# A change to a kernel

A Trainium2 kernel in Tile. Each change is traced through the code before it is run; then its result is given, and at the end why.

## The inputs

From the reference program:

~~~python
D_MODEL = 1024
BATCH = 1
SEQ = 256
DEPTH = 2
GRID_W = 64
CTX_LEN = 256
HEAD_DIM = 64
ROPE_THETA = 10000.0
A_HEADS = 8
A_KV_HEADS = 2
Q_BLOCK = 128
NA_HEADS = 8
NA_WIN_R = 8
NA_WIN_C = 16
ML_HEADS = 4
ML_HEAD_DIM = 128
ML_CHUNK = 64
N_BRANCH = 3
BRANCH_W = 512
N_GROUPS = 4
EXPERTS_PER_GROUP = 8
N_EXPERTS = N_GROUPS * EXPERTS_PER_GROUP
TOP_K = 2
D_EXPERT = 256
EPS = 1e-6
NEG_INF = -1e30
IN_SPLITS = (
    A_HEADS * HEAD_DIM, A_KV_HEADS * HEAD_DIM, A_KV_HEADS * HEAD_DIM,
    NA_HEADS * HEAD_DIM, NA_HEADS * HEAD_DIM, NA_HEADS * HEAD_DIM,
    ML_HEADS * ML_HEAD_DIM, ML_HEADS * ML_HEAD_DIM, ML_HEADS * ML_HEAD_DIM, ML_HEADS * ML_HEAD_DIM,
    2 * 2 * ML_HEADS,
    N_BRANCH * D_MODEL,
)
IN_WIDTH = sum(IN_SPLITS)
kernel_name = 'hybrid_gqa_natten_mlstm_hmoe_dit'
_drawn_inputs = setup_inputs
def setup_inputs(seed: int = 0) -> dict:
    key = jax.random.key(seed)
    ks = jax.random.split(key, 24)
    f32 = jnp.float32
    nrm = lambda k, shape, s: jax.random.normal(k, shape, f32) * s
    b_ml_i = nrm(ks[11], (DEPTH, 2, ML_HEADS), 0.1)
    b_ml_f = 3.0 + 3.0 * jax.random.uniform(ks[12], (DEPTH, 2, ML_HEADS), f32)
    return {
        'x': nrm(ks[0], (BATCH, SEQ, D_MODEL), 1.0),
        'c': nrm(ks[1], (BATCH, D_MODEL), 1.0),
        'ctx': nrm(ks[2], (BATCH, CTX_LEN, D_MODEL), 1.0),
        'c_ctx': nrm(ks[3], (D_MODEL,), 1.0),
        'w_mod': nrm(ks[4], (DEPTH, D_MODEL, 6 * D_MODEL), 0.5 * D_MODEL ** -0.5),
        'b_mod': nrm(ks[5], (DEPTH, 6 * D_MODEL), 0.02),
        'g_norm': 1.0 + nrm(ks[6], (DEPTH, 2, D_MODEL), 0.02),
        'w_in': nrm(ks[7], (DEPTH, D_MODEL, IN_WIDTH), D_MODEL ** -0.5),
        'b_merge': nrm(ks[8], (DEPTH, N_BRANCH, D_MODEL), 0.02),
        'g_qk': 1.0 + nrm(ks[9], (DEPTH, 4, HEAD_DIM), 0.02),
        'rpb': nrm(ks[10], (DEPTH, NA_HEADS, 2 * NA_WIN_R - 1, 2 * NA_WIN_C - 1), 0.1),
        'b_mlstm': jnp.stack([b_ml_i, b_ml_f], axis=2),
        'g_ml': 1.0 + nrm(ks[13], (DEPTH, ML_HEADS * ML_HEAD_DIM), 0.02),
        'w_branch': nrm(ks[14], (DEPTH, N_BRANCH, BRANCH_W, D_MODEL), BRANCH_W ** -0.5),
        'w_out': nrm(ks[15], (DEPTH, D_MODEL, D_MODEL), D_MODEL ** -0.5),
        'w_group': nrm(ks[16], (DEPTH, D_MODEL, N_GROUPS), D_MODEL ** -0.5),
        'b_group': nrm(ks[17], (DEPTH, N_GROUPS), 0.01),
        'w_router': nrm(ks[18], (DEPTH, D_MODEL, N_EXPERTS), D_MODEL ** -0.5),
        'b_router': nrm(ks[19], (DEPTH, N_EXPERTS), 0.01),
        'w_gate_up': nrm(ks[20], (DEPTH, N_EXPERTS, D_MODEL, 2 * D_EXPERT), D_MODEL ** -0.5),
        'w_down': nrm(ks[21], (DEPTH, N_EXPERTS, D_EXPERT, D_MODEL), D_EXPERT ** -0.5),
    }
def setup_inputs(seed=0):
    import zlib
    import numpy as np
    out = dict(_drawn_inputs(seed))
    spreads = {}
    factors = {'g_norm': 3.071,
     'b_merge': 8.0,
     'g_qk': 8.0,
     'rpb': 8.0,
     'g_ml': 8.0,
     'b_group': 8.0,
     'b_router': 7.69}
    for name, (base, spread) in spreads.items():
        noise = np.random.default_rng([zlib.crc32(name.encode()), seed]).standard_normal(out[name].shape)
        drawn = base * np.exp(spread * noise) if base else spread * noise
        out[name] = jnp.asarray(drawn.astype(out[name].dtype))
    for name, factor in factors.items():
        out[name] = (out[name] * factor).astype(out[name].dtype)
    return out
~~~

## The kernel

This version passes the check below. Parts that the changes do not touch are left out, as marked.

~~~python
from contextlib import ExitStack
import numpy as np
import concourse.bass as bass
import concourse.tile as tile
from concourse import mybir
from concourse._compat import with_exitstack
from concourse.masks import make_identity
F32 = mybir.dt.float32
F32R = mybir.dt.float32r
BF16 = mybir.dt.bfloat16
I32 = mybir.dt.int32
AF = mybir.ActivationFunctionType
ALU = mybir.AluOpType
AX = mybir.AxisListType
PSUM = bass.MemoryType.PSUM
DEPTH = 2
D = 1024
LAT = 256
CTX = 256
N = LAT + CTX
KT = D // 128
EPS = 1e-6
# ... lines 23 to 29 stand in the diff
    def __init__(self, tiles, per):
        self.tiles, self.per = tiles, per
    def __getitem__(self, k):
        return self.tiles[k // self.per][:, k % self.per]
@with_exitstack
def tile_backbone(ctx: ExitStack, tc: tile.TileContext, T, out):
    nc = tc.nc
    const = ctx.enter_context(tc.tile_pool(name="const", bufs=1))
    slab = ctx.enter_context(tc.tile_pool(name="slab", bufs=1))
    wp = ctx.enter_context(tc.tile_pool(name="wp", bufs=1))
    tp = ctx.enter_context(tc.tile_pool(name="tp", bufs=1))
    ps = ctx.enter_context(tc.tile_pool(name="ps", bufs=1, space=PSUM))
    cnt = [0]
# ... lines 43 to 49 stand in the diff
        t = slab.tile([128, 2048], dtype, tag=tag, name=nm(tag), bufs=SB[tag])
        v = t[:, :n]
        if len(shape) == 2:
            v = v.rearrange("p (a b) -> p a b", b=shape[1])
        elif len(shape) == 3:
            v = v.rearrange("p (a b c) -> p a b c", b=shape[1], c=shape[2])
        return v
    def t2(shape, dtype=F32, tag="t2", bufs=4):
        return tp.tile([128] + list(shape), dtype, tag=tag, name=nm(tag), bufs=bufs)
    def bank(tag, bufs):
        return ps.tile([128, 512], F32, tag=tag, name=nm(tag), bufs=bufs)
    def pmm():
        return bank("mm", 4)
    def pat():
        return bank("at", 2)
    def ptr():
        return bank("tr", 1)
    def transposed(dst, src, use=None):
        dst, src = (x if isinstance(x, list) else [x] for x in (dst, src))
        q, c = ptr(), 0
        n = dst[0].shape[1]
        for x in src:
            for i in range(n):
                nc.tensor.transpose(q[:, c:c + 128], x[:, 128 * i:128 * i + 128], ident)
# ... lines 74 to 78 left out
    def pao():
        return bank("ao", 1)
    def a2(shape, dtype=F32):
        return t2(shape, dtype, tag="a2", bufs=4)
    stream = ["p"]
    def small(shape, dtype=F32, tag=None, bufs=1):
        n = int(np.prod(shape))
        w = max(n, 8)
        if tag is None:
            if n <= 8:
                tag, bufs, w = "s1" + stream[0], (12 if stream[0] == "p" else 2), 8
            else:
                tag, bufs, w = "sm" + stream[0], (7 if stream[0] == "p" else 4), 32
        t = tp.tile([128, w], dtype, tag=tag, name=nm(tag), bufs=bufs)
        v = t[:, :n]
        if len(shape) == 2:
            v = v.rearrange("p (a b) -> p a b", b=shape[1])
        elif len(shape) == 3:
            v = v.rearrange("p (a b c) -> p a b c", b=shape[1], c=shape[2])
        return v
    ctile = {}
    def cst(name, shape, dtype=F32):
# ... lines 101 to 103 left out
    ident = cst("ident", [128])
    make_identity(nc, ident)
    ones = cst("ones", [8])
    nc.vector.memset(ones, 1.0)
    def load(name, shape, src, eng=None):
        t = cst(name, shape)
        (eng or nc.gpsimd).dma_start(t, src)
        return t
    cT = load("cT", [KT, 2], T["cT"], nc.sync)
    bmod = load("bmod", [DEPTH, 48], T["bmod"], nc.sync)
    gnorm = load("gnorm", [DEPTH, 2, KT], T["gnorm"], nc.sync)
    X = [None]
    def load_x(src, tag, nt, eng=nc.scalar):
        X[0] = slabs(tag, nt)
        n = X[0].per
        for i, t in enumerate(X[0].tiles):
            eng.dma_start(t, src[:, n * i:n * i + n, :nt])
    bmerge = load("bmerge", [DEPTH, 3, KT], T["bmerge"])
    gml = load("gml", [DEPTH, 4], T["gml"])
    gqkT = load("gqkT", [DEPTH, 4], T["gqkT"])
    bml = load("bml", [DEPTH, 16], T["bml"].partition_broadcast(128))
    cmask = load("cmask", [64], T["cmask"])
    mmask = cst("mmask", [2, 2, 256], BF16)
    nc.gpsimd.dma_start(mmask, T["mmask"])
    tri = t2([4, 128], tag="t2")
# ... lines 129 to 135 stand in the diff
        out=before, in0=iota8.unsqueeze(1).to_broadcast([128, 8, 8]), in1=iota8.unsqueeze(2).to_broadcast([128, 8, 8]),
        op=ALU.is_lt)
    iota32 = load("iota32", [32], T["iota32"])
    iotap = load("iotap", [1], T["iotap"])
    id32 = cst("id32", [32], F32R)
    nc.vector.tensor_copy(id32, tri[:, 2, 0:32])
    tribs = cst("tribs", [128], BF16)
    nc.vector.tensor_copy(tribs, tri[:, 3])
    onesb = cst("onesb", [128], BF16)
    nc.vector.memset(onesb, 1.0)
    powm = cst("powm", [8])
    nc.vector.memset(powm, -0.5)
    hbm = cst("hbm", [DEPTH, 3, KT])
    nc.vector.tensor_scalar(hbm, bmerge, 0.5, None, op0=ALU.mult)
    hgml = cst("hgml", [DEPTH, 4])
# ... lines 151 to 153 left out
    th = small([KT, 2])
    nc.scalar.activation(th, cT, AF.Tanh, bias=0.0, scale=0.5)
    c2 = small([KT, 2])
    nc.vector.scalar_tensor_tensor(c2, th, 1.0, cT, op0=ALU.add, op1=ALU.mult)
    nc.vector.tensor_scalar(cpad[:, 0:16].rearrange("p (k v) -> p k v", v=2), c2, 0.5, None, op0=ALU.mult)
    WB = 3
    def wraw(src, shape):
        t = wp.tile([128, 2048], F32, tag="wraw", name=nm("wraw"), bufs=WB)
        v = t[:, :shape[0] * shape[1]].rearrange("p (a b) -> p a b", b=shape[1])
        nc.sync.dma_start(v, src)
        return v
# ... lines 165 to 171 left out
        for src in pieces:
            hi = wp.tile([128, 1024], F32R, tag="whi", name=nm("whi"), bufs=3)
            lo = wp.tile([128, 1024], F32R, tag="wlo", name=nm("wlo"), bufs=3)
# ... lines 175 to 182 left out
    modT = [cst(f"modT{l}", [48, 2]) for l in range(DEPTH)]
# ... lines 184 to 187 left out
        for kk in range(2):
# ... lines 189 to 198 left out
        nc.vector.tensor_reduce(dst, view, axis=AX.X, op=ALU.add)
# ... lines 200 to 204 left out
        for _ in range(n):
            if len(mods) > stop:
                mod_chunk(*mods.pop(0), acc)
    class Stats:
        def __init__(self, nt, split=True):
# ... lines 210 to 224 left out
        def cols(self, p):
# ... lines 226 to 247 left out
    def norm_scale(l, which, ks):
        part = 0 if which == 0 else 3
# ... lines 250 to 256 left out
    def modulate(l, which, k, A, dst, xk, r, nt):
        part = 0 if which == 0 else 3
        xn = a2([512])
        (nc.gpsimd if k % 2 else nc.vector).tensor_tensor(out=xn[:, :nt], in0=xk[:, :nt], in1=r[:, :nt], op=ALU.mult)
        for v_ in range(nt // 256):
# ... lines 262 to 276 left out
    def slabs(tag, nq, dtype=F32):
        per = 2048 // nq
        return Slabs([s8(tag, [per, nq], dtype) for _ in range(KT // per)], per)
    def split_psum(hi, lo, p):
        nc.scalar.copy(hi, p)
        nc.vector.tensor_sub(lo, p, hi.bitcast(F32))
    def prep(src):
        return wsplit(wraw(src, [KT, 256]), [KT, 256])
    def mixers(l, need_ctx, xsrc, stats):
# ... lines 286 to 288 left out
        def scaled(ks, A=None):
# ... lines 290 to 296 left out
        def shifted(ks, A=None):
# ... lines 298 to 328 left out
        if l == 0:
# ... lines 330 to 342 left out
                nc.sync.dma_start(x.tiles[i // 2][:, 2 * (i % 2):2 * (i % 2) + 2], T["xT"][:, 2 * i:2 * i + 2])
            wm = {4: mod_w(4, "h")}
            w0 = wraw(win[12], [KT, 256])
# ... lines 346 to 399 left out
        def proj_t(src, ntt, wid=256):
# ... lines 401 to 417 left out
        def proj_f(src, nt, use, hh=hh, hl=hl):
# ... lines 419 to 461 left out
        def to_T(parts, H, dst, gain, lat_gain):
            for p in range(H // 2):
                q = pmm()
                for t in range(2 * len(parts)):
                    src = parts[t // 2][:, t % 2, 2 * p:2 * p + 2, :].rearrange("p h d -> p (h d)")
# ... lines 467 to 487 left out
        def attention(qT, kTv, vof, bias, yh, yl):
            def part(p, o, lat):
                k0, nkt = (0, 4) if lat else (2, 2)
                q0, nk = 128 * k0, 128 * nkt
                for qt in range(2):
                    PT = tp.tile([128, 2, 4, 128], F32, tag="PT", name=nm("PT"), bufs=PTB)
                    q = slice(q0 + 128 * qt, q0 + 128 * qt + 128)
                    S = [pat()[:, :nk] for _ in range(2)]
# ... lines 496 to 505 left out
                    if lat:
                        P = [a2([512]) for _ in range(2)]
                    else:
                        P = a2([512])
                        P = [P[:, 0:256], P[:, 256:512]]
# ... lines 511 to 542 left out
        def merge(br, yh, yl, G=None):
            for c in range(4):
                wb = wsplit(wraw(T["wbr"][l, br, c], [4, 256]), [4, 256])
                def branch(i, g):
                    f = 2 * c + i
                    bp = pmm()
                    cc = slice(128 * i, 128 * i + 128)
# ... lines 550 to 607 left out
        nc.scalar.activation(ab, ab, AF.Exp, bias=0.0, scale=-1.0)
        nc.scalar.activation(ab, ab, AF.Ln, bias=1.0, scale=1.0)
# ... lines 610 to 642 left out
        def gate_rows(h):
            nG[h] = tp.tile([128, 2, 512], F32, tag="PT", name=nm("nG"), bufs=PTB)
            for d in range(2):
                gp = pao()
# ... lines 647 to 655 left out
        def scan_tiles(h, lat):
# ... lines 657 to 659 left out
            W = s8(("y", "y", "mg")[unit[0] % 3], [2, 2, 512])
# ... lines 661 to 678 left out
            for j in range(2):
                t = tb + j
                S = pat() if lat else Sb[:, 256 * j:256 * j + 256]
# ... lines 682 to 694 left out
            for j in range(2):
                P = W[:, j, 0, :nk]
# ... lines 697 to 780 left out
        def bias(p, qt):
# ... lines 782 to 792 left out
        w0 = []
# ... lines 794 to 798 left out
        load_x(xsrc, "qkv", nq)
        xT = X[0]
        mh = slabs("h", nq, F32R)
        ml = slabs("h", nq, F32R)
        for k in range(KT):
            nc.scalar.activation(mh[k][:, :nq], merged[0][k][:, :nq], AF.Copy, scale=0.5)
# ... lines 805 to 808 left out
        for c in range(4):
            wh, wl = wsplit(w0[c], [KT, 256]) if c < len(w0) else prep(T["wout"][l, c])
            for i in range(2):
                f = 2 * c + i
                p = pmm()
                cc = slice(128 * i, 128 * i + 128)
                for k in range(KT):
                    mm3(p[:, :nq], wh[k][:, cc], wl[k][:, cc], mh[k][:, :nq], ml[k][:, :nq], k == 0, k == KT - 1)
                for v_ in range(nq // 256):
                    s = slice(256 * v_, 256 * v_ + 256)
                    nc.vector.scalar_tensor_tensor(
                        xT[f][:, s], p[:, s], modT[l][:, 16 + f, v_:v_ + 1], xT[f][:, s], op0=ALU.mult, op1=ALU.add)
                st.step(xT[f])
                rt.step(xT[f], f)
# ... lines 823 to 867 stand in the diff
            mt = tp.tile([128, 4, 256], F32, tag="PT", name=nm("mt"), bufs=PTB).rearrange("p a b -> p (a b)")
            w = mt[:, 0:288].rearrange("p (k e) -> p k e", e=36)
            nc.gpsimd.dma_start(w, T["wr"][l])
            br = mt[:, 936:972]
            nc.gpsimd.dma_start(br, T["br"][l].partition_broadcast(128))
            self.lg = mt[:, 0:144].rearrange("p (t e) -> p t e", e=36)
            self.A = norm_scale(l, 1, slice(0, KT))
            self.c = mt[:, 864:936].rearrange("p (v e) -> p v e", e=36)
            self.wA = []
            cp = pat()
            for v_ in range(nt // 256):
                wa = mt[:, 288 * (v_ + 1):288 * (v_ + 2)].rearrange("p (k e) -> p k e", e=36)
                nc.vector.tensor_tensor(
                    out=wa, in0=w, in1=self.A[:, :, v_:v_ + 1].to_broadcast([128, KT, 36]), op=ALU.mult)
                self.wA.append(wa)
                for k in range(KT):
                    nc.tensor.matmul(
                        cp[:, 36 * v_:36 * v_ + 36], lhsT=modT[l][:, 24 + k, v_:v_ + 1].to_broadcast([128, 128]),
                        rhs=w[:, k], start=(k == 0), stop=(k == KT - 1))
                nc.vector.tensor_tensor(out=self.c[:, v_], in0=cp[:, 36 * v_:36 * v_ + 36], in1=br, op=ALU.add)
# ... lines 888 to 893 left out
        def finish(self, st):
            ntt = self.nt // 128
            r = self.r = st.cols(self.ps[:, 256:256 + 2 * ntt])
            lg = self.lg[:, :ntt]
            nc.vector.tensor_tensor(
                out=lg, in0=self.ps[:, :36 * ntt].rearrange("p (t e) -> p t e", e=36),
                in1=r.unsqueeze(2).to_broadcast([128, ntt, 36]), op=ALU.mult)
            for v_ in range(self.nt // 256):
                c = slice(2 * v_, 2 * v_ + 2)
                nc.vector.tensor_tensor(
                    out=lg[:, c], in0=lg[:, c], in1=self.c[:, v_:v_ + 1].to_broadcast([128, 2, 36]), op=ALU.add)
            return self.lg
    def first_max(src, shape, iota_b, red_shape):
        mx = small(red_shape)
        nc.vector.tensor_reduce(mx, src, axis=AX.X, op=ALU.max)
        full = [128] + list(shape)
        eq = small(shape)
        nc.vector.tensor_tensor(out=eq, in0=src, in1=mx.unsqueeze(2).to_broadcast(full), op=ALU.is_equal)
        nc.vector.scalar_tensor_tensor(eq, eq, -64.0, iota_b, op0=ALU.mult, op1=ALU.add)
        ix = small(red_shape)
        nc.vector.tensor_reduce(ix, eq, axis=AX.X, op=ALU.min)
        nc.vector.tensor_tensor(out=eq, in0=eq, in1=ix.unsqueeze(2).to_broadcast(full), op=ALU.is_equal)
        return mx, eq
# ... lines 917 to 928 stand in the diff
        gmx, goh = first_max(lgg, [ntt, 4], iota4, [ntt])
        le = t2([512])[:, :ntt * 32].rearrange("p (t g e) -> p t g e", t=ntt, g=4)
        nc.vector.tensor_tensor(
            out=le, in0=lg[:, :ntt, 4:36].rearrange("p t (g e) -> p t g e", g=4),
            in1=goh.unsqueeze(3).to_broadcast([128, ntt, 4, 8]), op=ALU.mult)
        les = small([ntt, 8])
        nc.vector.tensor_reduce(les, le.rearrange("p t g e -> p t e g"), axis=AX.X, op=ALU.add)
        big = [128, ntt, 8, 8]
        lj, li = les.unsqueeze(2).to_broadcast(big), les.unsqueeze(3).to_broadcast(big)
        ge, gt = (t2([512])[:, :ntt * 64].rearrange("p (t i j) -> p t i j", t=ntt, i=8) for _ in range(2))
        nc.vector.tensor_tensor(out=ge, in0=lj, in1=li, op=ALU.is_ge)
        nc.vector.tensor_tensor(out=gt, in0=lj, in1=li, op=ALU.is_gt)
        nc.vector.tensor_tensor(
            out=ge, in0=ge, in1=before.unsqueeze(1).to_broadcast(big), op=ALU.mult)
        nc.vector.tensor_tensor(out=ge, in0=ge, in1=gt, op=ALU.max)
        place = small([ntt, 8])
        nc.vector.tensor_reduce(place, ge, axis=AX.X, op=ALU.add)
        oh = small([ntt, 8])
        nc.vector.tensor_scalar(oh, place, 2.0, None, op0=ALU.is_lt)
        sel = tp.tile([128, 4, 32], BF16, tag="sel", name=nm("sel"), bufs=1)
        gb = goh.unsqueeze(3).to_broadcast([128, ntt, 4, 8])
        nc.vector.tensor_tensor(
            out=sel[:, :ntt].rearrange("p t (g e) -> p t g e", g=4), in0=gb,
            in1=oh.unsqueeze(2).to_broadcast([128, ntt, 4, 8]), op=ALU.mult)
# ... lines 953 to 961 stand in the diff
        key = rw[:, :ntt, 64:96]
        nc.vector.scalar_tensor_tensor(key, sel[:, :ntt], 1024.0, rkv, op0=ALU.mult, op1=ALU.add)
        ge = small([ntt, 4])
        nc.vector.tensor_tensor(out=ge, in0=lgg, in1=gmx.unsqueeze(2).to_broadcast([128, ntt, 4]), op=ALU.subtract)
        nc.scalar.activation(ge, ge, AF.Exp)
        pg = small([ntt])
        nc.vector.tensor_reduce(pg, ge, axis=AX.X, op=ALU.add)
        m1 = small([ntt])
        nc.vector.tensor_reduce(m1, les, axis=AX.X, op=ALU.max)
        pe = small([ntt, 8])
        nc.vector.tensor_tensor(out=pe, in0=les, in1=m1.unsqueeze(2).to_broadcast([128, ntt, 8]), op=ALU.subtract)
# ... lines 973 to 975 left out
        nc.vector.tensor_reduce(den, pe, axis=AX.X, op=ALU.add)
        nc.vector.tensor_mul(den, den, pg)
        nc.vector.reciprocal(den, den)
        nc.vector.tensor_tensor(out=pe, in0=pe, in1=den.unsqueeze(2).to_broadcast([128, ntt, 8]), op=ALU.mult)
        nc.vector.tensor_tensor(
            out=dw[:, :ntt].rearrange("p t (g e) -> p t g e", g=4), in0=gb,
            in1=pe.unsqueeze(2).to_broadcast([128, ntt, 4, 8]), op=ALU.mult)
        whi = tp.tile([128, 4, 32], F32R, tag="hn", name=nm("dwh"), bufs=1)
        nc.vector.tensor_copy(whi[:, :ntt], dw[:, :ntt])
        nc.vector.tensor_copy(rw[:, :ntt, 0:32], whi[:, :ntt].bitcast(F32))
        nc.vector.tensor_sub(rw[:, :ntt, 32:64], dw[:, :ntt], whi[:, :ntt].bitcast(F32))
        rT = []
        tq = ptr()
        for t in range(ntt):
            nc.tensor.transpose(tq[:96, 128 * t:128 * t + 128], rw[:, t], ident)
        rwT = tp.tile([128, 512], F32R, tag="ropet", name=nm("rwT"), bufs=1)
        nc.vector.tensor_copy(rwT[:96, :nt], tq[:96, :nt])
        mx = small([1])
        nc.vector.tensor_reduce(mx, key, axis=AX.XY, op=ALU.max)
        mp = ptr()
        nc.tensor.matmul(mp[0:1, 0:128], lhsT=mx, rhs=ident, start=True, stop=True)
        mi = tp.tile([1, 8], I32, tag="mi", name=nm("mi"), bufs=1)
        nc.vector.tensor_reduce(mi[:, 0:1], mp[0:1, 0:128], axis=AX.X, op=ALU.max)
        r = st.rows(rt.r)
        hth, htl = [], []
        for i in range(ntt // 2):
            hth.append(s8("h", [2, D], F32R))
            htl.append(s8("h", [2, D], F32R))
        for g in range(4):
            hk = []
            for k in (2 * g, 2 * g + 1):
                hk.append(t2([512]))
                modulate(l, 1, k, rt.A[:, k], hk[-1], xT[k], r, nt)
            for i in range(ntt // 2):
                q = pmm()
                for j in range(2):
                    for n_ in range(2):
                        o = 256 * j + 128 * n_
                        nc.tensor.transpose(
# ... lines 1015 to 1163 stand in the diff
                w = s8("qkv", [KT, 256])
                nc.sync.dma_start(w, T["wmod"][mods[0]])
                mod_chunk(*mods.pop(0), pat, w)
        top = nc.values_load(mi[0:1, 0:1], min_val=0, max_val=2048,
                             skip_runtime_bounds_check_because="the key is 1024 + a rank below 512, or a rank")
        with tc.If(top >= 1024 + CAP):
            over = t2([512])[:, :ntt * 32].rearrange("p (t e) -> p t e", e=32)
            nc.vector.tensor_scalar(over, key, float(1024 + CAP), None, op0=ALU.is_ge)
            nc.vector.tensor_tensor(out=dw[:, :ntt], in0=dw[:, :ntt], in1=over, op=ALU.mult)
            ec = mt[:, 512:544]
            nc.vector.tensor_copy(ec, iota32)
            hT = Slabs([s8("mg", [4, N]) for _ in range(2)], 4)
            for t in range(ntt):
                for k in range(KT):
                    q = ptr()
                    c = slice(128 * k, 128 * k + 128)
# ... lines 1180 to 1224 stand in the diff
                    nxt[0].step(xT[f])
            else:
                for f in range(0, KT, 2):
                    emit(f)
        return nxt[0]
    st, rt = mixers(0, True, T["xT"], None)
    st = moe(0, N, st, rt)
    sp = ctx.enter_context(tc.tile_pool(name="spill", bufs=1, space=bass.MemoryType.DRAM))
    xs = sp.tile([128, KT, N], F32, name="xs")
    for i in range(2):
        nc.scalar.dma_start(xs[:, 4 * i:4 * i + 4], X[0].tiles[i])
    st, rt = mixers(1, False, xs, st)
    moe(1, LAT, st, rt)
def _pack(inputs):
    a = {k: np.asarray(v) for k, v in inputs.items()}
    P = 128
    def kmaj(w):
        return np.ascontiguousarray(w.reshape(w.shape[0] // P, P, w.shape[1]).transpose(1, 0, 2))
    T = {}
    tok = np.concatenate([a["x"][0], a["ctx"][0]], axis=0)
    T["xT"] = kmaj(tok.T)
    T["cT"] = kmaj(np.stack([a["c"][0], a["c_ctx"]], axis=1))
    T["bmod"] = np.ascontiguousarray(a["b_mod"].reshape(DEPTH, 48, P).transpose(2, 0, 1))
    T["gnorm"] = np.ascontiguousarray(a["g_norm"].reshape(DEPTH, 2, KT, P).transpose(3, 0, 1, 2))
    T["bmerge"] = np.ascontiguousarray(a["b_merge"].reshape(DEPTH, 3, KT, P).transpose(3, 0, 1, 2))
# ... lines 1250 to 1252 left out
    T["bml"] = np.ascontiguousarray(a["b_mlstm"].reshape(DEPTH, 16))
    c = np.arange(64)
    dc = np.clip(c[None] - c[:, None] + 15, 0, 30)
    rpb = a["rpb"][:, :, :, dc].transpose(0, 1, 3, 2, 4)
    rpb = np.stack([np.concatenate([rpb[:, :, :, 7 - r:11 - r] for r in (2 * qt, 2 * qt + 1)], axis=2)
                    for qt in range(2)], axis=2)
    T["rpb"] = np.ascontiguousarray(
        rpb.reshape(DEPTH, 4, 2, 2, P, 4, 64).transpose(0, 1, 3, 4, 2, 5, 6).reshape(DEPTH, 4, 2, P, 8, 64))
    T["wmod"] = np.ascontiguousarray(
        a["w_mod"].reshape(DEPTH, KT, P, 24, 256).transpose(0, 3, 2, 1, 4))
    w = a["w_in"]
    aq = np.concatenate([np.arange(64 * h, 64 * h + 64) for h in A_ORDER])
    cols = np.concatenate([
        np.arange(512, 768), aq, np.arange(1280, 2304), np.arange(768, 1280),
        np.arange(3328 + 256, 3840), np.arange(2304, 3328), np.arange(3840, 4352), np.arange(4368, 7440)])
    assert len(cols) == 28 * 256
    T["win"] = np.ascontiguousarray(
        w[:, :, cols].reshape(DEPTH, KT, P, 28, 256).transpose(0, 3, 2, 1, 4))
    pc = np.concatenate([np.arange(3328, 3328 + 256), np.arange(4352, 4368)])
    T["winp"] = np.ascontiguousarray(w[:, :, pc].reshape(DEPTH, KT, P, 272).transpose(0, 2, 1, 3))
    wb = a["w_branch"].copy()
    wb[:, 0] = a["w_branch"][:, 0][:, aq]
    T["wbr"] = np.ascontiguousarray(wb.reshape(DEPTH, 3, 4, P, 4, 256).transpose(0, 1, 4, 3, 2, 5))
    T["wout"] = np.ascontiguousarray(a["w_out"].reshape(DEPTH, KT, P, 4, 256).transpose(0, 3, 2, 1, 4))
    T["wr"] = np.ascontiguousarray(
# ... lines 1278 to 1286 stand in the diff
    C = {}
    t = np.arange(LAT)
    row, col = (t // 64).astype(np.float32), (t % 64).astype(np.float32)
    inv = np.float32(10000.0) ** (-np.arange(16, dtype=np.float32) / np.float32(16))
    ang = np.concatenate([row[:, None] * inv, col[:, None] * inv], axis=-1).astype(np.float32)
    cs = np.stack([np.cos(ang), np.sin(ang)], axis=1).astype(np.float32)
    C["rope"] = np.ascontiguousarray(cs.reshape(2, 128, 2, 32).transpose(1, 0, 2, 3))
    c = np.arange(64)
    st = np.clip(c - 8, 0, 48)
    ok = (c[None] >= st[:, None]) & (c[None] < st[:, None] + 16)
    cm = np.where(ok, 0.0, NEG).astype(np.float32)
    C["cmask"] = np.concatenate([cm, cm], axis=0)
    s = np.arange(256)
    mm = np.zeros((2, 2, 128, 256), np.float32)
    for qt in range(2):
        q = np.arange(128) + 128 * qt
        mm[qt, 0] = np.where(s[None] <= q[:, None], 0.0, -NEG)
        mm[qt, 1] = np.where(s[None] >= q[:, None], 0.0, -NEG)
    C["mmask"] = np.ascontiguousarray(mm.transpose(2, 0, 1, 3)).astype(mybir.dt.np(BF16))
    p = np.arange(128)
# ... lines 1307 to 1322 stand in the diff
    }
    out = nc.dram_tensor("out_x", (128, KT, LAT), F32, kind="ExternalOutput").ap()
    with tile.TileContext(nc, schedule_with_timeline_sim=True) as tc:
        tile_backbone(tc, T, out)
    r = run_bass_kernel_spmd(nc, [{"in_" + n: v for n, v in arrays.items()}], core_ids=[0])
    y = np.asarray(r.results[0]["out_x"])
    return np.ascontiguousarray(y.transpose(2, 1, 0).reshape(1, LAT, D))
~~~

## The check

Each version is built for the chip and then run in the instruction-level simulator with its race detector on. The run must end, and the outputs must be finite and agree with the reference within bounds. A version can fail by a data race, a semaphore race, a deadlock, NaN or inf, wrong values, a read of memory that it has not written, or a refusal by the build. The simulator fills memory that was never written with NaN and refuses most reads of bytes that still belong to an earlier tile. Tile gives a tile its slot at its first write; tiles of one tag take their slots in the order in which the code first writes them, while other ready work may be reordered; a deadlock over slots is found when the kernel is built.

## Change 1, to the kernel above

~~~diff
--- before.py
+++ after.py
@@ -23,7 +23,7 @@
 NEG = -1e30
 E_NUM = 32
 DE = 256
-CAP = 64
+CAP = 32
 PTB = 3
 A_ORDER = (0, 4, 1, 5, 2, 6, 3, 7)
 class Slabs:
@@ -43,7 +43,7 @@
     def nm(p):
         cnt[0] += 1
         return f"{p}_{cnt[0]}"
-    SB = {"h": 4, "mg": 2, "qkv": 6, "y": 2}
+    SB = {"h": 4, "mg": 2, "qkv": 6, "y": 3}
     def s8(tag, shape, dtype=F32):
         n = int(np.prod(shape))
         assert n <= 2048
@@ -129,7 +129,7 @@
     nc.gpsimd.dma_start(tri, T["tri"])
     trib = cst("trib", [2, 128], BF16)
     nc.vector.tensor_copy(trib, tri[:, 0:2])
-    iota64 = load("iota64", [64], T["iota64"])
+    iotas = load("iotas", [CAP], T["iotas"])
     iota8 = load("iota8", [8], T["iota8"])
     before = cst("before", [8, 8])
     nc.vector.tensor_tensor(
@@ -823,45 +823,36 @@
         start_fetch(l, nq)
         return st, rt
     fetched, slot_tags, lead = {}, [], []
-    last_pair = E_NUM // 2 - 1
+    NQ = E_NUM // 4
     def start_fetch(l, nt):
         if nt == N:
-            slot_tags[:] = ["qkv"] * 4 + ["mg"] * 2 + ["wraw"] * 3
+            slot_tags[:] = ["qkv"] * 4 + ["wraw"] * 3
+            fetch_up(l, 0, range(4))
         else:
             slot_tags[:] = ["qkv"] * 4 + ["mg", "y"] + ["qkv"] + ["h"] * 2 + ["wraw"] * 2 + ["mg", "wraw"] + ["whi", "wlo"] * 3
-        for hf in range(1 if nt == N else 2):
-            fetch_up(l, 0, (hf,))
-            fetch_up(l, 1, (hf,))
-        if nt != N:
+            fetch_up(l, 0)
+            fetch_up(l, 1)
             fetch_down(l, 0)
-    def fetch_slots(k, n):
+    def fetch_slot(src):
         def slot(k):
             tag = slot_tags.pop(0)
             if tag not in ("mg", "y"):
                 slot_tags.append(tag)
             if tag not in ("wraw", "whi", "wlo"):
-                return s8(tag, [k, n])
-            t = wp.tile([128, k * n], F32R if tag != "wraw" else F32, tag=tag, name=nm(tag), bufs=WB)
-            return (t.bitcast(F32) if tag != "wraw" else t).rearrange("p (a b) -> p a b", b=n)
+                return s8(tag, [k, 512])
+            t = wp.tile([128, k * 512], F32R if tag != "wraw" else F32, tag=tag, name=nm(tag), bufs=WB)
+            return (t.bitcast(F32) if tag != "wraw" else t).rearrange("p (a b) -> p a b", b=512)
         h = 2 if slot_tags[0] in ("whi", "wlo") else 1
-        return Slabs([slot(k // h) for _ in range(h)], k // h)
-    def fill(w, src, cols=slice(None)):
+        w = Slabs([slot(4 // h) for _ in range(h)], 4 // h)
         for i, t in enumerate(w.tiles):
-            nc.sync.dma_start(t[:, :, cols], src[:, w.per * i:w.per * i + w.per, cols])
-    def fetch_up(l, pr, hfs=(0, 1)):
-        if pr <= last_pair:
-            gu = fetched.setdefault(("up", pr), [[None, None], [None, None]])
-            for hf in hfs:
-                for e in range(2):
-                    gu[e][hf] = fetch_slots(4, 512)
-                    fill(gu[e][hf], T["wgu"][l, 2 * pr + e, :, 4 * hf:4 * hf + 4])
-    def fetch_down(l, pr):
-        if pr <= last_pair:
-            wd = fetched["down", pr] = [fetch_slots(2, D) for _ in range(2)]
-            halves = [slice(0, 512), slice(512, D)] if pr == last_pair else [slice(None)]
-            for cols in halves:
-                for e in range(2):
-                    fill(wd[e], T["wdn"][l, 2 * pr + e], cols)
+            nc.sync.dma_start(t, src[:, w.per * i:w.per * i + w.per])
+        return w
+    def fetch_up(l, q, ks=range(KT)):
+        if q < NQ:
+            fetched.setdefault(("up", q), []).extend(fetch_slot(T["wgu"][l, q, k]) for k in ks)
+    def fetch_down(l, q):
+        if q < NQ:
+            fetched["down", q] = [[fetch_slot(T["wdn"][l, q, cc, kk]) for kk in range(2)] for cc in range(2)]
     class Router:
         def __init__(self, l, nt):
             self.l, self.nt, self.ps = l, nt, pat()
@@ -917,12 +908,12 @@
     def moe(l, nt, st, rt):
         xT = X[0]
         ntt = nt // 128
-        npair = E_NUM // 2
+        ns = nt // 256
         lg = rt.finish(st)
         if l == 0:
             mod_fill(5)
-            fetch_up(l, 0, (1,))
-            fetch_up(l, 1, (1,))
+            fetch_up(l, 0, range(4, KT))
+            fetch_up(l, 1)
             fetch_down(l, 0)
         iota4 = iota8[:, 0:4].unsqueeze(1).to_broadcast([128, ntt, 4])
         lgg = lg[:, :ntt, 0:4]
@@ -953,9 +944,9 @@
         rk = pat()
         rkv = rk[:, :ntt * 32].rearrange("p (t e) -> p t e", e=32)
         for t in range(ntt):
-            for j in range(t + 1):
+            for j in range(2 * (t // 2), t + 1):
                 nc.tensor.matmul(
-                    rkv[:, t], lhsT=(tribs if j == t else onesb), rhs=sel[:, j], start=(j == 0), stop=(j == t))
+                    rkv[:, t], lhsT=(tribs if j == t else onesb), rhs=sel[:, j], start=(j % 2 == 0), stop=(j == t))
         mt = tp.tile([128, 4, 256], F32, tag="PT", name=nm("mt"), bufs=PTB).rearrange("p a b -> p (a b)")
         rw = mt[:, 0:384].rearrange("p (t e) -> p t e", e=96)
         dw = mt[:, 384:512].rearrange("p (t e) -> p t e", e=32)
@@ -1015,149 +1006,148 @@
                             q[:, o:o + 128], hk[n_][:, 256 * i + 128 * j:256 * i + 128 * j + 128], ident)
                 c = slice(256 * g, 256 * g + 256)
                 split_psum(hth[i][:, :, c], htl[i][:, :, c], q.rearrange("p (j c) -> p j c", j=2))
-        ys = {}
-        Cs = {}
+        ys, Cs, ths = {}, {}, {}
         nxt = [None]
-        def combine(pairs):
-            if l == 0 and pairs[-1] == npair - 1:
+        def combine(q):
+            if l == 0 and q == NQ - 1:
                 nxt[0] = Stats(nt, False)
             for f in range(KT):
                 p = pmm()
-                n_ = 0
-                for pr in pairs:
+                for v_ in range(ns):
+                    c = slice(256 * v_, 256 * v_ + 256)
                     for part in range(2):
                         nc.tensor.matmul(
-                            p[:, :nt], lhsT=ys[pr][:, part, 128 * f:128 * f + 128], rhs=Cs[pr][:, :nt],
-                            start=(n_ == 0), stop=(n_ == 2 * len(pairs) - 1))
-                        n_ += 1
-                for v_ in range(nt // 256):
+                            p[:, c], lhsT=ys[q, v_][:, part, 128 * f:128 * f + 128], rhs=Cs[q][:, c],
+                            start=(part == 0), stop=(part == 1))
+                for v_ in range(ns):
                     c = slice(256 * v_, 256 * v_ + 256)
                     nc.vector.scalar_tensor_tensor(
                         xT[f][:, c], p[:, c], modT[l][:, 40 + f, v_:v_ + 1], xT[f][:, c], op0=ALU.mult, op1=ALU.add)
                 if nxt[0] is not None:
                     nxt[0].step(xT[f])
-                if l == DEPTH - 1 and pairs[-1] == npair - 1 and f % 2 == 1:
+                if l == DEPTH - 1 and q == NQ - 1 and f % 2 == 1:
                     emit(f - 1)
         def emit(f):
             nc.sync.dma_start(out[:, f:f + 2], xT.tiles[0][:, f:f + 2])
-        def one_hots(q):
+        def one_hots(o):
             if nt == N:
                 t_ = wp.tile([128, 1024], F32R, tag="whi", name=nm("whi"), bufs=3)
             else:
                 t_ = tp.tile([128, 1024], F32R, tag="PT", name=nm("S"), bufs=PTB)
-            S = t_[:, :256 * ntt].rearrange("p (t e s) -> p t e s", t=ntt, e=4)
+            S = t_[:, :256 * ntt].rearrange("p (t e s) -> p t e s", t=ntt, e=8)
             for j in range(ntt):
                 nc.vector.tensor_tensor(
-                    out=S[:, j], in0=rw[:, j, 64 + 4 * q:68 + 4 * q].unsqueeze(2).to_broadcast([128, 4, 64]),
-                    in1=iota64.unsqueeze(1).to_broadcast([128, 4, 64]), op=ALU.is_equal)
-            return t_[:, :256 * ntt].rearrange("p (t n) -> p t n", t=ntt)
-        def gather(S, xe, k2):
+                    out=S[:, j], in0=rw[:, j, 64 + 8 * o:72 + 8 * o].unsqueeze(2).to_broadcast([128, 8, CAP]),
+                    in1=iotas.unsqueeze(1).to_broadcast([128, 8, CAP]), op=ALU.is_equal)
+            return t_[:, :256 * ntt].rearrange("p (v t n) -> p v t n", t=2, n=256)
+        def gather(S, v_, xe, k2):
             p = pmm()
             for k in (2 * k2, 2 * k2 + 1):
-                for t in range(ntt):
+                for t in range(2):
                     for part, ht in enumerate((hth, htl)):
                         nc.tensor.matmul(
                             p[:, 256 * (k % 2):256 * (k % 2) + 256],
-                            lhsT=ht[t // 2][:, t % 2, 128 * k:128 * k + 128], rhs=S[:, t],
-                            start=(t == 0 and part == 0), stop=(t == ntt - 1 and part == 1))
+                            lhsT=ht[v_][:, t, 128 * k:128 * k + 128], rhs=S[:, v_, t],
+                            start=(t == 0 and part == 0), stop=(t == 1 and part == 1))
             nc.scalar.copy(xe[:, 2 * k2:2 * k2 + 2], p.rearrange("p (k n) -> p k n", k=2))
         whs = tp.tile([128, 16], F32, tag="whs", name=nm("whs"), bufs=1)
         def scatter_mats(q):
-            sx = t2([4, 64], F32R)
-            nc.vector.tensor_copy(sx[:96], id32[:96, 4 * q:4 * q + 4].unsqueeze(2).to_broadcast([96, 4, 64]))
+            sx = t2([4, CAP], F32R)
+            nc.vector.tensor_copy(sx[:96], id32[:96, 4 * q:4 * q + 4].unsqueeze(2).to_broadcast([96, 4, CAP]))
             sx = sx.rearrange("p e s -> p (e s)")
             if nt == N:
-                ct = wp.tile([128, 1024], F32R, tag="wlo", name=nm("wlo"), bufs=3)
+                C = wp.tile([128, 1024], F32R, tag="wlo", name=nm("wlo"), bufs=3)
             else:
-                ct = t2([512], F32R)
-            for pi in range(2):
-                pr = 2 * q + pi
-                C = ct[:, nt * pi:nt * pi + nt]
-                Cs[pr] = C
-                kb = pao()
-                nc.tensor.matmul(
-                    kb[:, :nt], lhsT=sx[64:96, 128 * pi:128 * pi + 128], rhs=rwT[64:96, :nt], start=True, stop=True)
-                nc.vector.tensor_scalar(C[:, :nt], kb[:, :nt], iotap, None, op0=ALU.is_equal)
-                wbk = pao()
-                nc.tensor.matmul(
-                    wbk[:, :nt], lhsT=sx[0:64, 128 * pi:128 * pi + 128], rhs=rwT[0:64, :nt], start=True, stop=True)
-                junk = t2([512])
+                C = t2([512], F32R)
+            Cs[q] = C
+            kb = pao()
+            nc.tensor.matmul(kb[:, :nt], lhsT=sx[64:96], rhs=rwT[64:96, :nt], start=True, stop=True)
+            nc.vector.tensor_scalar(C[:, :nt], kb[:, :nt], iotap, None, op0=ALU.is_equal)
+            wbk = pao()
+            nc.tensor.matmul(wbk[:, :nt], lhsT=sx[0:64], rhs=rwT[0:64, :nt], start=True, stop=True)
+            junk = t2([512])
+            for v_ in range(ns):
+                c = slice(256 * v_, 256 * v_ + 256)
                 nc.vector.tensor_tensor_reduce(
-                    junk[:, :nt], wbk[:, :nt], C[:, :nt].bitcast(F32), 0.5, 0.0, ALU.mult, ALU.add, whs[:, pr:pr + 1])
-        def gate_up(pr, xe, gp, ks=range(KT)):
-            gu = fetched["up", pr]
+                    junk[:, c], wbk[:, c], C[:, c].bitcast(F32), 0.5, 0.0, ALU.mult, ALU.add,
+                    whs[:, 2 * q + v_:2 * q + v_ + 1])
+        def gate_up(q, xe, gps, ks=range(KT)):
             for k in ks:
-                for e in range(2):
-                    s0 = 128 * (pr % 2) + 64 * e
-                    nc.tensor.matmul(
-                        gp[64 * e:64 * e + 64], lhsT=xe[:, k, s0:s0 + 64], rhs=gu[e][k // 4][k % 4],
-                        start=(k == 0), stop=(k == KT - 1))
-        def swiglu(pr, gp):
+                w = fetched["up", q][k]
+                for v_ in range(ns):
+                    for e in range(4):
+                        s0 = 128 * (q % 2) + CAP * e
+                        nc.tensor.matmul(
+                            gps[v_][CAP * e:CAP * e + CAP], lhsT=xe[v_][:, k, s0:s0 + CAP], rhs=w[e],
+                            start=(k == 0), stop=(k == KT - 1))
+        def swiglu(q, v_, gp):
             th = a2([512])
             nc.scalar.activation(th[:, 0:256], gp[:, 0:256], AF.Tanh, bias=0.0, scale=0.5)
             nc.vector.scalar_tensor_tensor(
                 th[:, 0:256], th[:, 0:256], 1.0, gp[:, 0:256], op0=ALU.add, op1=ALU.mult)
             nc.vector.scalar_tensor_tensor(
-                th[:, 256:512], th[:, 0:256], whs[:, pr:pr + 1], gp[:, 256:512], op0=ALU.mult, op1=ALU.mult)
-            return th
-        def act_T(th):
-            q = ptr()
-            for i in range(2):
-                nc.tensor.transpose(q[:, 128 * i:128 * i + 128], th[:, 256 + 128 * i:384 + 128 * i], ident)
-            aT = t2([2, 256], tag="kva", bufs=2)[:, :, 0:128]
-            nc.scalar.copy(aT, q[:, 0:256].rearrange("p (a b) -> p a b", a=2))
+                th[:, 256:512], th[:, 0:256], whs[:, 2 * q + v_:2 * q + v_ + 1], gp[:, 256:512],
+                op0=ALU.mult, op1=ALU.mult)
+            ths[q, v_] = th
+        def act_T(q):
+            p = ptr()
+            for v_ in range(ns):
+                for i in range(2):
+                    c = 256 * v_ + 128 * i
+                    nc.tensor.transpose(p[:, c:c + 128], ths[q, v_][:, 256 + 128 * i:384 + 128 * i], ident)
+            aT = t2([ns, 2, 128], tag="kva", bufs=2)
+            nc.scalar.copy(aT, p[:, 0:nt].rearrange("p (v a b) -> p v a b", v=ns, a=2))
             return aT
-        def down(pr, aT):
-            wd = fetched.pop(("down", pr))
-            y = s8("mg", [2, D], F32R)
-            ys[pr] = y
+        def down(q, aT):
+            wd = fetched.pop(("down", q))
+            for v_ in range(ns):
+                ys[q, v_] = s8("mg", [2, D], F32R)
             for cc in range(2):
-                yp = pmm()
-                for kk in range(2):
-                    for e in range(2):
-                        nc.tensor.matmul(
-                            yp[64 * e:64 * e + 64], lhsT=aT[:, kk, 64 * e:64 * e + 64],
-                            rhs=wd[e][kk][:, 512 * cc:512 * cc + 512], start=(kk == 0), stop=(kk == 1))
                 c = slice(512 * cc, 512 * cc + 512)
-                split_psum(y[:, 0, c], y[:, 1, c], yp)
-            if pr % 2 == 1:
-                combine([pr - 1, pr])
-        def ahead(pr):
-            fetch_up(l, pr + 2)
-            fetch_down(l, pr + 1)
+                for v_ in range(ns):
+                    yp = pmm()
+                    for kk in range(2):
+                        for e in range(4):
+                            nc.tensor.matmul(
+                                yp[CAP * e:CAP * e + CAP], lhsT=aT[:, v_, kk, CAP * e:CAP * e + CAP],
+                                rhs=wd[cc][kk][e], start=(kk == 0), stop=(kk == 1))
+                    split_psum(ys[q, v_][:, 0, c], ys[q, v_][:, 1, c], yp)
         S = one_hots(0)
-        xe = s8("y", [KT, 256])
+        xe = [s8("y", [KT, 256]) for _ in range(ns)]
         scatter_mats(0)
-        gps = [pat(), pat()]
+        gps = [pat() for _ in range(ns)]
         for hf in range(2):
             for k2 in (2 * hf, 2 * hf + 1):
-                gather(S, xe, k2)
-            for pr in range(2):
-                gate_up(pr, xe, gps[pr], range(4 * hf, 4 * hf + 4))
-        pend = None
-        for q in range(8):
-            if q < 7:
-                S = one_hots(q + 1)
-                xe_next = s8("y", [KT, 256])
+                for v_ in range(ns):
+                    gather(S, v_, xe[v_], k2)
+            gate_up(0, xe, gps, range(4 * hf, 4 * hf + 4))
+        for q in range(NQ):
+            o = q // 2
+            if q % 2 == 0 and o < 3:
+                S = one_hots(o + 1)
+                xe_next = []
             if q > 0:
-                scatter_mats(q)
-            for pi in range(2):
-                pr = 2 * q + pi
-                if pend is not None:
-                    aT = act_T(pend[1])
-                ahead(pr)
-                gp = gps[pi] if q == 0 else pat()
-                if q > 0:
-                    gate_up(pr, xe, gp)
-                th = swiglu(pr, gp)
-                if pend is not None:
-                    down(pend[0], aT)
-                pend = pr, th
-                if q < 7:
-                    gather(S, xe_next, 2 * pi)
-                    gather(S, xe_next, 2 * pi + 1)
-            xe = xe_next
-        down(pend[0], act_T(pend[1]))
+                aT = act_T(q - 1)
+                gps = [pat() for _ in range(ns)]
+                gate_up(q, xe, gps)
+            for v_ in range(ns):
+                swiglu(q, v_, gps[v_])
+            fetch_up(l, q + 2)
+            fetch_down(l, q + 1)
+            if q > 0:
+                down(q - 1, aT)
+                combine(q - 1)
+            if q + 1 < NQ:
+                scatter_mats(q + 1)
+            if o < 3:
+                if ns == 2 or q % 2 == 0:
+                    xe_next.append(s8("y", [KT, 256]))
+                for k2 in range(4) if ns == 2 else (2 * (q % 2), 2 * (q % 2) + 1):
+                    gather(S, len(xe_next) - 1, xe_next[-1], k2)
+                if q % 2 == 1:
+                    xe = xe_next
+        down(NQ - 1, act_T(NQ - 1))
+        combine(NQ - 1)
         if l == 0:
             lead.append((prep(T["win"][1, 12]), norm_scale(1, 0, slice(0, KT))))
             for _ in range(5):
@@ -1180,45 +1170,47 @@
                     nc.tensor.matmul(q[:, :128], lhsT=hth[t // 2][:, t % 2, c].bitcast(F32), rhs=ident, start=True, stop=False)
                     nc.tensor.matmul(q[:, :128], lhsT=htl[t // 2][:, t % 2, c].bitcast(F32), rhs=ident, start=False, stop=True)
                     nc.vector.tensor_copy(hT[k][:, 128 * t:128 * t + 128], q[:, :128])
-            with tc.For_i(0, E_NUM, 1) as e:
-                g0 = wraw(T["wgu"][l, bass.ds(e, 1), :, 0:4].rearrange("o p k n -> (o p) k n"), [4, 512])
-                g1 = wraw(T["wgu"][l, bass.ds(e, 1), :, 4:8].rearrange("o p k n -> (o p) k n"), [4, 512])
-                w0 = wraw(T["wdn"][l, bass.ds(e, 1)].rearrange("o p k n -> (o p) k n"), [2, 1024])
-                wq = small([32])
-                nc.vector.tensor_scalar(wq, ec, 0.0, 0.5, op0=ALU.is_equal, op1=ALU.mult)
-                nc.vector.tensor_scalar(ec, ec, -1.0, None, op0=ALU.add)
-                pickd = t2([512])[:, :ntt * 32].rearrange("p (t e) -> p t e", e=32)
-                nc.vector.tensor_tensor(
-                    out=pickd, in0=dw[:, :ntt], in1=wq.unsqueeze(1).to_broadcast([128, ntt, 32]), op=ALU.mult)
-                wt = small([ntt])
-                nc.vector.tensor_reduce(wt, pickd, axis=AX.X, op=ALU.add)
-                aT = s8("y", [2, 512])
-                for t in range(ntt):
-                    gp = pat()
-                    for k in range(KT):
-                        nc.tensor.matmul(
-                            gp, lhsT=hT[k][:, 128 * t:128 * t + 128], rhs=(g0, g1)[k // 4][:, k % 4],
-                            start=(k == 0), stop=(k == KT - 1))
-                    th = t2([512])
-                    nc.scalar.activation(th[:, 0:256], gp[:, 0:256], AF.Tanh, bias=0.0, scale=0.5)
-                    nc.vector.scalar_tensor_tensor(
-                        th[:, 0:256], th[:, 0:256], 1.0, gp[:, 0:256], op0=ALU.add, op1=ALU.mult)
-                    nc.vector.scalar_tensor_tensor(
-                        th[:, 256:512], th[:, 0:256], wt[:, t:t + 1], gp[:, 256:512], op0=ALU.mult, op1=ALU.mult)
-                    q = ptr()
-                    for i in range(2):
-                        nc.tensor.transpose(q[:, 128 * i:128 * i + 128], th[:, 256 + 128 * i:384 + 128 * i], ident)
-                    nc.scalar.copy(aT[:, :, 128 * t:128 * t + 128], q[:, 0:256].rearrange("p (a b) -> p a b", a=2))
-                for f in range(KT):
-                    p = pmm()
-                    for kk in range(2):
-                        nc.tensor.matmul(
-                            p[:, :nt], lhsT=w0[:, kk, 128 * f:128 * f + 128], rhs=aT[:, kk, :nt],
-                            start=(kk == 0), stop=(kk == 1))
-                    for v_ in range(nt // 256):
-                        c = slice(256 * v_, 256 * v_ + 256)
+            with tc.For_i(0, NQ, 1) as q4:
+                for e in range(4):
+                    g0, g1 = (wraw(
+                        T["wgu"][l, bass.ds(q4, 1), 4 * hf:4 * hf + 4, :, e].rearrange("o k p n -> p (o k) n"), [4, 512])
+                        for hf in range(2))
+                    w0 = wraw(T["wdn"][l, bass.ds(q4, 1), :, :, :, e].rearrange("o c k p n -> p (o c k) n"), [4, 512])
+                    wq = small([32])
+                    nc.vector.tensor_scalar(wq, ec, 0.0, 0.5, op0=ALU.is_equal, op1=ALU.mult)
+                    nc.vector.tensor_scalar(ec, ec, -1.0, None, op0=ALU.add)
+                    pickd = t2([512])[:, :ntt * 32].rearrange("p (t e) -> p t e", e=32)
+                    nc.vector.tensor_tensor(
+                        out=pickd, in0=dw[:, :ntt], in1=wq.unsqueeze(1).to_broadcast([128, ntt, 32]), op=ALU.mult)
+                    wt = small([ntt])
+                    nc.vector.tensor_reduce(wt, pickd, axis=AX.X, op=ALU.add)
+                    aT = s8("y", [2, 512])
+                    for t in range(ntt):
+                        gp = pat()
+                        for k in range(KT):
+                            nc.tensor.matmul(
+                                gp, lhsT=hT[k][:, 128 * t:128 * t + 128], rhs=(g0, g1)[k // 4][:, k % 4],
+                                start=(k == 0), stop=(k == KT - 1))
+                        th = t2([512])
+                        nc.scalar.activation(th[:, 0:256], gp[:, 0:256], AF.Tanh, bias=0.0, scale=0.5)
                         nc.vector.scalar_tensor_tensor(
-                            xT[f][:, c], p[:, c], modT[l][:, 40 + f, v_:v_ + 1], xT[f][:, c], op0=ALU.mult, op1=ALU.add)
+                            th[:, 0:256], th[:, 0:256], 1.0, gp[:, 0:256], op0=ALU.add, op1=ALU.mult)
+                        nc.vector.scalar_tensor_tensor(
+                            th[:, 256:512], th[:, 0:256], wt[:, t:t + 1], gp[:, 256:512], op0=ALU.mult, op1=ALU.mult)
+                        q = ptr()
+                        for i in range(2):
+                            nc.tensor.transpose(q[:, 128 * i:128 * i + 128], th[:, 256 + 128 * i:384 + 128 * i], ident)
+                        nc.scalar.copy(aT[:, :, 128 * t:128 * t + 128], q[:, 0:256].rearrange("p (a b) -> p a b", a=2))
+                    for f in range(KT):
+                        p = pmm()
+                        for kk in range(2):
+                            nc.tensor.matmul(
+                                p[:, :nt], lhsT=w0[:, 2 * (f // 4) + kk, 128 * (f % 4):128 * (f % 4) + 128], rhs=aT[:, kk, :nt],
+                                start=(kk == 0), stop=(kk == 1))
+                        for v_ in range(nt // 256):
+                            c = slice(256 * v_, 256 * v_ + 256)
+                            nc.vector.scalar_tensor_tensor(
+                                xT[f][:, c], p[:, c], modT[l][:, 40 + f, v_:v_ + 1], xT[f][:, c], op0=ALU.mult, op1=ALU.add)
             if nxt[0] is not None:
                 nxt[0].n = 0
                 for f in range(KT):
@@ -1278,9 +1270,9 @@
         np.concatenate([a["w_group"], a["w_router"]], axis=2).reshape(DEPTH, KT, P, 36).transpose(0, 2, 1, 3))
     T["br"] = np.ascontiguousarray(np.concatenate([a["b_group"], a["b_router"]], axis=1))
     T["wgu"] = np.ascontiguousarray(
-        a["w_gate_up"].reshape(DEPTH, E_NUM, KT, P, 512).transpose(0, 1, 3, 2, 4))
+        a["w_gate_up"].reshape(DEPTH, 8, 4, KT, P, 512).transpose(0, 1, 3, 4, 2, 5))
     T["wdn"] = np.ascontiguousarray(
-        a["w_down"].reshape(DEPTH, E_NUM, 2, P, D).transpose(0, 1, 3, 2, 4))
+        a["w_down"].reshape(DEPTH, 8, 4, 2, P, 2, 512).transpose(0, 1, 5, 3, 4, 2, 6))
     T.update(_constants())
     return T
 def _constants():
@@ -1307,16 +1299,16 @@
     C["tri"] = np.ascontiguousarray(np.stack(
         [(p[:, None] <= p[None]), (p[:, None] >= p[None]), (p[:, None] % 32 == p[None]), (p[:, None] < p[None])],
         axis=1).astype(np.float32))
-    C["iota64"] = np.tile(np.arange(64, dtype=np.float32) + 1024, (128, 1))
+    C["iotas"] = np.tile(np.arange(CAP, dtype=np.float32) + 1024, (128, 1))
     C["iota32"] = np.tile(np.arange(32, dtype=np.float32), (128, 1))
     C["iota8"] = np.tile(np.arange(8, dtype=np.float32), (128, 1))
-    C["iotap"] = (np.arange(128) % 64 + 1024).astype(np.float32).reshape(128, 1)
+    C["iotap"] = (np.arange(128) % CAP + 1024).astype(np.float32).reshape(128, 1)
     return C
 def kernel(**inputs):
     import concourse.bacc as bacc
     from concourse.bass_utils import run_bass_kernel_spmd
     arrays = _pack(inputs)
-    nc = bacc.Bacc("TRN2", target_bir_lowering=False, num_devices=1)
+    nc = bacc.Bacc("TRN2", target_bir_lowering=False, num_devices=1, dynamic_dma_scratch_size=4096)
     T = {
         n: nc.dram_tensor("in_" + n, v.shape, mybir.dt.from_np(v.dtype), kind="ExternalInput").ap()
         for n, v in arrays.items()
~~~

### Trace

1. The diff, hunk by hunk.
 - `CAP` 64 to 32; tag `y` 2 to 3 slots; `iota64` becomes `iotas`.
 - `start_fetch`, `fetch_slot`, `fetch_up`, `fetch_down`: weights are fetched per quad of experts into one slot per `k`; dictionary `fetched`, list `slot_tags`, tags qkv, wraw, mg, y, h, whi, wlo.
 - `moe` head: `ns = nt // 256`; the layer 0 prefetch is altered.
 - Rank matmuls: ranks restart for every 256 tokens (`rkv`, one `at` bank).
 - The body of `moe`: `combine`, `one_hots`, `gather`, `scatter_mats`, `gate_up`, `swiglu`, `act_T`, `down` and the main loop; tags y, mg, a2, kva, t2, whi, wlo, PT and banks at, mm, ao, tr.
 - The overflow branch loops over quads; `wgu` and `wdn` are repacked; `iotap` is taken mod CAP; the DMA scratch is set to 4096.

2. Ranks. For t=3, `range(2 * (t // 2), t + 1)` is j=2,3, with start at j=2 and stop at j=3. For t=1 it is j=0,1. Each group ends before the next opens, so a bank-wide clear of written bits harms no open sum. Closed.

3. Packing. `wgu` becomes (2, 8, KT, P, 4, 512), so `T["wgu"][l, q, k]` is [128, 4, 512]. `wdn` becomes (2, 8, cc, kk, P, 4, 512), so `[l, q, cc, kk]` is also [128, 4, 512]. A slot holds 4·512 = 2048 elements, and `w[e]` through `Slabs` is [128, 512]. The fallback index `2 * (f // 4) + kk` matches the order (c k). Closed.

4. One-hots. `S` has 8·32 = 256 columns per token tile. At o=3, `rw[:, j, 88:96]` stays inside 96. Quad q reads `xe` from column `128 * (q % 2) + 32 * e`, which is expert 4q+e. `iotap` gives p%32+1024, and row 32e+s of `kb` holds expert 4q+e. `whs` needs column 2·7+1 = 15 of 16. Closed.

5. PSUM in `gate_up`. Four groups are open in one bank, at output partitions 0, 32, 64 and 96. Does one start clear another group? The Trainium skill's PSUM page says that the zero region is the bank times the 32-partition quadrants written, so groups in different quadrants are independent. All have K=128, so no different row tiles meet. The TensorE page accepts output starts 0/32/64/96. In `combine` and `gather` the column groups run one after another. Closed.

6. Slots of `y` in layer 0. `xe` takes two; `xe_next[0]` at q=0 takes the third; `xe_next[1]` at q=1 needs the slot of `xe[0]`, whose last reader `gate_up(1, xe)` stands earlier in that trip. At q=2 the slot of `xe[1]` is free likewise. The last pair is made at q=4 and q=5 and read at 6 and 7. Closed.

7. Slots of `mg` in layer 0. `ys[q, 0]` and `ys[q, 1]` take both; `combine(q)` reads them before `down(q + 1)` writes. `th` needs two of four `a2` slots, and `aT` is 512 elements wide, as before. Closed.

8. The weight ring in layer 0, taken alone: 4 qkv slots plus 3 wraw slots. `fetch_up(l, 0)` puts k=0..3 in qkv and k=4..6 in wraw; k=7 takes the qkv slot of up-0 k=0. For this, the tile of up-0 k=0 must be released after `gate_up(0, xe, gps, range(0, 4))`. Fetch order is up0, up1, down0, up2, down1, and use order is the same, so the ring would turn, provided each up tile's last reader is the `gate_up` of its own layer.

9. Is that proviso true? The writer of the names is
 `fetched.setdefault(("up", q), []).extend(...)`
 and the reader is
 `w = fetched["up", q][k]`.
 The key has no layer in it. `fetched, slot_tags, lead = {}, [], []` stands at the level of `tile_backbone`, once for both layers. `down` removes its entry with `fetched.pop(("down", q))`, but nothing printed removes an "up" entry. `start_fetch` resets only `slot_tags[:]`. Before the change the list was filled by assignment, `gu[e][hf] = fetch_slots(4, 512)`, so layer 1 replaced layer 0's tiles and no removal was needed.

10. By hand: after layer 0, `fetched["up", 0]` has 8 entries: 4 from `fetch_up(l, 0, range(4))` and 4 from `fetch_up(l, 0, range(4, KT))`. In layer 1, `start_fetch` calls `fetch_up(l, 0)`, and `extend` makes 16. `gate_up(0, ...)` in layer 1 reads indices 0..7, which are layer 0's tiles. The same happens for q=1..7. Layer 1's own weights sit at indices 8..15 and are never read by any matmul. Could an omitted line clear the dictionary? The printed hunks cover every fetch function and the whole main loop, and the old code had no need of a clear; nothing printed supports one.

11. How does this show first? Tile traces all instructions, then gives each tile a release that depends on all of its accessors. The tile of up-0 k=0 (layer 0) now has an accessor in layer 1's `gate_up(0)`. Its qkv slot is therefore held until layer 1.

12. The cycle. In layer 0, six qkv slots exist: two hold `X` at nt=512 and four hold up-0 k=0..3. Up-0 k=7 wants a fifth fetch tile of qkv, and all four earlier ones wait for layer 1's `gate_up`. Layer 0's `gate_up(0, ..., range(4, 8))` needs up-0 k=7; layer 1 needs layer 0's `combine` through `xT`, `st` and `xs`. So up-0 k=7 waits for layer 1, and layer 1 waits for up-0 k=7. `X`'s two tiles cannot free a slot either, since `combine` in layer 0 still updates them. This does not depend on the schedule.

13. Correction to step 8: the ring is not sound, since its proviso fails. If stale tiles were released earlier instead, layer 1 would read bytes owned by other tiles; the stated dependence of releases on all accessors puts the slot deadlock first.

14. Remaining places. In layer 1, 16 up fetches use the 13 single slots (5 qkv, 2 mg, 1 y, 2 h, 3 wraw) and three whi/wlo pairs, and down-0 then takes qkv again; the counts fit, but the build does not get there. In the overflow branch, `"o k p n -> p (o k) n"` merges a size-1 dimension with a slice of 4 of 8; whether the builder minds is not shown. It is passed at tracing and is a lesser risk.

15. Weighing. The certain fault is the "up" list that is extended across layers: it keeps layer 0's weight tiles alive until layer 1, and the slots of `qkv` run out at the eighth tile of the first quad. The forecast is a slot deadlock found when the kernel is built; a refused or stale read is the next likeliest form of the same fault.

Verdict before the run: it deadlocks (chance of passing: 4 in 100).

### Result

The version deadlocked.

~~~text
DeadlockException: Deadlock detected!
Tile qkv_1072_6087 (needed by I-6088, InstDMACopy from kernel.py::848) is waiting for a slot of tag 'qkv' of pool 'slab' (bufs=6); all of that tag's slots are held by qkv_1002_5610, qkv_1003_5611, qkv_1048_5972, qkv_1049_5974, qkv_1050_5976, qkv_1051_5978.
Tile wraw_1076_6095 (needed by I-6096, InstDMACopy from kernel.py::848) is waiting for a slot of tag 'wraw' of pool 'wp' (bufs=3); all of that tag's slots are held by wraw_1069_6081, wraw_1070_6083, wraw_1071_6085.
Tile ao_1260_7018 (needed by I-7019, InstMatmult from kernel.py::1067) is waiting for a slot of tag 'ao' of pool 'ps' (bufs=1); all of that tag's slots are held by ao_1259_7015.
Tile wlo_1258_7014 (needed by I-7017, InstTensorScalarPtr from kernel.py::1065) is waiting for a slot of tag 'wlo' of pool 'wp' (bufs=3); all of that tag's slots are held by wlo_1143_6297, wlo_1173_6491, wlo_1215_6750.
If the tiles on a line above must be live at the same time, raise bufs= for their tag or give some of them another tag.
  line 1317, in kernel: with tile.TileContext(nc, schedule_with_timeline_sim=True) as tc:
~~~

## Trying a fix

Steps 9 to 12 found this. `qkv_1072_6087` is up-0 k=7; `qkv_1048` to `qkv_1051` are k=0..3, and `wraw_1069` to `wraw_1071` are k=4..6. The wlo and ao waits follow from it. A repair can drop layer 0's entries before layer 1 fetches; `start_fetch` is that boundary.

~~~diff
--- before.py
+++ after.py
@@ -826,4 +826,5 @@
     NQ = E_NUM // 4
     def start_fetch(l, nt):
+        fetched.clear()
         if nt == N:
             slot_tags[:] = ["qkv"] * 4 + ["wraw"] * 3
~~~

Layer 1 then builds its "up" lists afresh, so indices 0..7 are its own tiles and layer 0's are released after their own `gate_up`. By that point every "down" entry is popped, so nothing needed is lost. The hidden risks are a slot shortage in layer 1's mixed ring, where recounting mg, y, h and t2 finds enough, and wrong values in the new quad layout or the overflow branch. Passing is likely. Chance of passing: 85 in 100.

The patched version passed the check.

The run confirms that emptying `fetched` in `start_fetch` removes the deadlock and that the outputs then agree; the patched version was not run on a chip. The patch cures the fault for the check, stale weights in layer 1 included, adds no wait and gives up no part of the change. Putting the layer in the key, in `fetch_up` and in `gate_up`, is another place to mend. The hunks were tested only together.

## Why change 1 failed

Tile generates a tile's release from all of its accessors, so a read of an old tile in a later layer holds the slot until that layer. This is Tile's own rule, applied to a dictionary that both layers share. Before the change the key had no layer either, but `gu[e][hf] = fetch_slots(4, 512)` put the new tiles in place of the old ones, and layer 1 read its own.

On a chip. The build stops while the instructions are being ordered, so no program exists and nothing reaches a chip.

The trace in hindsight. Steps 9 to 12 decided it: the key without a layer, the 16 entries, the held `qkv` slots and the wait of k=7 on layer 1.

Step 10 partly rested on lines left out, asking whether an omitted line could clear the dictionary. The deadlock, and its end once `fetched.clear()` was added, settle that none did so in time. The doubt in step 14 about merging `"o k p n -> p (o k) n"` is settled as to the build, since the patched version keeps it unchanged. The same pass agrees with the packing, indexing and slot counts of steps 3, 4, 6 and 7.

To carry over. When a store of tiles shared by two layers changes from assignment to `extend` or append, check that its key carries the layer or that something empties it. Otherwise a later layer's reads reach the earlier tiles and hold their slots.
